# A change to a kernel

A Trainium2 kernel in raw Bass. Each change is traced through the code before it is run; then its result is given, and at the end why.

## The inputs

From the reference program:

~~~python
D_MODEL = 1024
BATCH = 1
SEQ = 2048
DEPTH = 2
DEC_BATCH = 8
DEC_SEQ = 4
PAST_LEN = 2048
PAGE_SIZE = 128
FOX_HEAD_DIM = 128
FOX_HEADS = D_MODEL // FOX_HEAD_DIM
FOX_WIDTH = FOX_HEADS * FOX_HEAD_DIM
Q_BLOCK = 128
N_MEM = 256
X_HEADS = 4
X_HEAD_DIM = 128
X_WIDTH = X_HEADS * X_HEAD_DIM
POOL_WINDOWS = (2, 4, 8, 16)
POOL_GROUPS = len(POOL_WINDOWS)
POOL_WIDTH = D_MODEL
POOL_GC = POOL_WIDTH // POOL_GROUPS
POOL_HIST = max(POOL_WINDOWS) - 1
BRANCH_WIDTH = FOX_WIDTH + X_WIDTH
FOX_IN = 3 * FOX_WIDTH + FOX_HEADS + X_WIDTH + BRANCH_WIDTH
POOL_IN = POOL_WIDTH + X_WIDTH + BRANCH_WIDTH
EPS = 1e-6
kernel_name = 'hybrid_fox_pool_memxattn_step'
_drawn_inputs = setup_inputs
def setup_inputs(seed: int = 0) -> dict:
    key = jax.random.key(seed)
    ks = jax.random.split(key, 20)
    f32 = jnp.float32
    n_pages = PAST_LEN // PAGE_SIZE
    n_used = DEC_BATCH * n_pages
    n_pool = n_used + (n_used + 3) // 4
    def nrm(k, shape, s=1.0):
        return s * jax.random.normal(k, shape, f32)
    page_table = jax.random.permutation(ks[9], n_pool)[:n_used].reshape(DEC_BATCH, n_pages).astype(jnp.int32)
    return {
        'x_prompt': nrm(ks[0], (BATCH, SEQ, D_MODEL)),
        'x_sample': nrm(ks[1], (DEC_BATCH, DEC_SEQ, D_MODEL)),
        'mem_prompt': nrm(ks[2], (BATCH, N_MEM, D_MODEL)),
        'cache_fox_k': nrm(ks[3], (n_pool, PAGE_SIZE, FOX_HEADS, FOX_HEAD_DIM)),
        'cache_fox_v': nrm(ks[4], (n_pool, PAGE_SIZE, FOX_HEADS, FOX_HEAD_DIM)),
        'cache_fox_logf': jax.nn.log_sigmoid(nrm(ks[5], (n_pool, PAGE_SIZE, FOX_HEADS)) + 4.0),
        'cache_mem_k': nrm(ks[6], (DEPTH, DEC_BATCH, N_MEM, X_HEADS, X_HEAD_DIM)),
        'cache_mem_v': nrm(ks[7], (DEPTH, DEC_BATCH, N_MEM, X_HEADS, X_HEAD_DIM)),
        'state_pool': nrm(ks[8], (DEC_BATCH, POOL_HIST, POOL_WIDTH)),
        'page_table': page_table,
        'norm_pre': 1.0 + nrm(ks[10], (DEPTH, D_MODEL), 0.1),
        'norm_post': 1.0 + nrm(ks[11], (DEPTH, D_MODEL), 0.1),
        'mem_norm': 1.0 + nrm(ks[12], (DEPTH, D_MODEL), 0.1),
        'w_mem_kv': nrm(ks[13], (DEPTH, D_MODEL, 2 * X_WIDTH), D_MODEL ** -0.5),
        'fox_w_in': nrm(ks[14], (D_MODEL, FOX_IN), D_MODEL ** -0.5),
        'fox_b_f': nrm(ks[15], (FOX_HEADS,), 0.01),
        'pool_w_in': nrm(ks[16], (D_MODEL, POOL_IN), D_MODEL ** -0.5),
        'pool_w_group': nrm(ks[17], (POOL_GROUPS, POOL_GC, POOL_GC), POOL_GC ** -0.5),
        'pool_scale': 1.0 + nrm(ks[18], (POOL_WIDTH,), 0.1),
        'w_out': nrm(ks[19], (DEPTH, BRANCH_WIDTH, D_MODEL), BRANCH_WIDTH ** -0.5),
    }
def setup_inputs(seed=0):
    import zlib
    import numpy as np
    out = dict(_drawn_inputs(seed))
    spreads = {}
    factors = {'fox_b_f': 21.467}
    for name, (base, spread) in spreads.items():
        noise = np.random.default_rng([zlib.crc32(name.encode()), seed]).standard_normal(out[name].shape)
        drawn = base * np.exp(spread * noise) if base else spread * noise
        out[name] = jnp.asarray(drawn.astype(out[name].dtype))
    for name, factor in factors.items():
        out[name] = (out[name] * factor).astype(out[name].dtype)
    return out
~~~

## The kernel

This version passes the check below. Parts that the changes do not touch are left out, as marked.

~~~python
from contextlib import ExitStack
import concourse.bass as bass
from concourse import mybir
from concourse.alu_op_type import AluOpType as ALU
F32 = mybir.dt.float32
F32R = mybir.dt.float32r
BF16 = mybir.dt.bfloat16
I32 = mybir.dt.int32
ACT = mybir.ActivationFunctionType
AX = mybir.AxisListType
ds = bass.ds
P = 128
# ... lines 13 to 15 left out
NQ = SEQ // P
DB, TN = 8, 4
NS = DB * TN
# ... lines 19 to 21 left out
FH, XH, HD = 8, 4, 128
XW = XH * HD
BW = D + XW
# ... lines 25 to 46 left out
def make_constants(nc, stack):
# ... lines 48 to 70 left out
    return dict(ident=ident, ones=ones, ones_r=ones_r, ident_b=ident_b, mask_b=mask_b), Work(1, [(0, 1)], dict(pool=pool, pe=pe))
class Work:
    def __init__(self, steps, plan, programs):
        self.steps, self.plan, self.programs = steps, plan, programs
    def due(self, at):
        for (a0, n0), (a1, n1) in zip(self.plan, self.plan[1:]):
            if at < a1:
                return n0 + max(0, int((n1 - n0) * (at - a0) / (a1 - a0)))
        return self.plan[-1][1]
# ... lines 80 to 101 left out
class Half:
    def __init__(self, states, chunks, stores, ready, token_outs=None):
        self.states, self.chunks, self.stores, self.ready, self.token_outs = states, chunks, stores, ready, token_outs
def project_pass(nc, tag, const, banks, w, halves, columns, zT, bufs, rows, works, past_gates=None):
# ... lines 106 to 122 left out
    with ExitStack() as s:
# ... lines 124 to 238 left out
        def _(dve):
            beside = Beside(works, "dve", dve)
            def split(t):
# ... lines 242 to 250 left out
            split(0)
            beside.advance(0)
            for t in range(1, FIRST):
                split(t)
            for n, t, ch, part, q, at in slots():
                if part is not None:
                    continue
                if opens(n, q) is not None:
                    split(opens(n, q))
# ... lines 260 to 262 left out
        def _(pe):
            beside = Beside(works, "pe", pe)
            beside.advance(0)
            for n, t, ch, part, q, at in slots():
# ... lines 267 to 281 left out
                if q == 0 and t % N0 == 0:
                    half(t).ready(pe, ch)
# ... lines 284 to 319 left out
def prompt_gates(nc, stack, room, const, bank, zT, f_row, bias_f, lf_prompt, cT, plan, ready, freed=()):
# ... lines 321 to 334 left out
    def sp(sp):
        for i in range(STEPS):
            if i == 0:
                for sem, v in freed:
                    sp.wait_ge(sem, v)
                ready(sp)
# ... lines 341 to 378 left out
        for i in range(STEPS):
            if i == 2:
                dve.wait_ge(f_in, 32)
                dve.wait_ge(abs_d, 1)
                nc.vector.tensor_scalar(fT[:, :], fT[:, :], b_col[:, :], 0.0, ALU.add, ALU.min).then_inc(low_d, 1)
            if i == 5:
                dve.wait_ge(low_d, 1)
                dve.wait_ge(log_d, 1)
                nc.vector.tensor_sub(fT[:, :], fT[:, :], mag[:, :]).then_inc(sub_d, 1)
            if i == 6:
                dve.wait_ge(tr_d, 1)
                nc.vector.tensor_copy(lf[:, :, :], bank[:, 0:NQ * FH].rearrange("p (n h) -> p n h", h=FH)).then_inc(lf_d, 1)
                dve.wait_ge(lf_d, 1)
                dve.wait_ge(zer, 2)
                nc.vector.tensor_copy(pad[0][:, Z:, :], lf[:, :, :]).then_inc(scan_d, 1)
            if i == 7:
                for n, step in enumerate((1, 2, 4, 8)):
                    dve.wait_ge(scan_d, n + 1)
                    nc.vector.tensor_add(pad[(n + 1) % 2][:, Z:, :], pad[n % 2][:, Z:, :],
                                         pad[n % 2][:, Z - step:Z - step + NQ, :]).then_inc(scan_d, 1)
            yield
    def pe(pe):
        for i in range(STEPS):
            if i == 6:
                pe.wait_ge(sub_d, 1)
                for n in range(NQ):
                    last = nc.tensor.transpose(bank[:, n * FH:(n + 1) * FH], fT[:, n * P:(n + 1) * P], ident[0:FH, 0:FH])
                last.then_inc(tr_d, 1)
            if ROUND0 <= i < ROUND0 + ROUNDS:
                r = i - ROUND0
                if r == 0:
                    pe.wait_ge(scan_d, 5)
                    pe.wait_ge(tri, 2)
                else:
                    pe.wait_ge(row_d, r)
                for m in range(4):
                    n = 4 * r + m
                    out = bank[0:FH, m * P:(m + 1) * P]
                    nc.tensor.matmul(out, lf[:, n, :], upto[:, :], start=True, stop=False)
                    last = nc.tensor.matmul(out, pad[0][:, Z - 1 + n, :], ones[:, :], start=False, stop=True)
                last.then_inc(ct_d, 1)
            yield
    return Work(STEPS, plan, dict(sp=sp, pool=pool, pe=pe, act=act, dve=dve))
def fox_attention(nc, const, banks, zT, cT, bT, v_out, staging, output):
    ident, ones_r, ident_b, mask_b = (const[n] for n in ("ident", "ones_r", "ident_b", "mask_b"))
    QB, NB, LAG, CK = 2, 3, 2, 4
    QW, CC = QB * P, 512
    NCH = NQ // QB
    NS_, NJ = FH * NQ, FH * NCH
    pieces = [(q + 4) // 4 for q in range(NQ)] * FH
    first = [sum(pieces[:n]) for n in range(NS_ + 1)]
    S_BANKS, T_BANKS = banks[0:4], banks[4:6]
    OUT = [(banks[6 + n][:, 0:QW], banks[6 + n][:, QW:2 * QW]) for n in range(2)]
    with ExitStack() as s:
        c = Core(nc, s, "fa")
        raws = [staging[:, n, :].rearrange("p (u c) -> p u c", u=2) for n in range(2)]
        q_hi, q_lo = (c.sb(n, [P, SEQ], F32R) for n in ("q_hi", "q_lo"))
        k_hi, k_lo = (c.sb(n, [P, 2, SEQ], F32R) for n in ("k_hi", "k_lo"))
        v = c.sb("v", [P, 2, SEQ])
        c_bc, decay = c.sb("c_bc", [P, SEQ]), c.sb("decay", [P, SEQ])
        sc = c.sb("sc", [P, NB, SEQ])
        pT = c.sb("pT", [P, 2, NQ, QW])
        gate, mix = c.sb("gate", [P, 2, QW]), c.sb("mix", [P, 2, QW])
        mx, nm = c.sb("mx", [P, NB, 4]), c.sb("nm", [P, NB])
        rs, rr = c.sb("rs", [P, 2, QB]), c.sb("rr", [P, 2, QB])
        dg = c.sb("dg", [P, QB, P])
        dg_hi, dg_lo = (c.sb(n, [P, QB, P], F32R) for n in ("dg_hi", "dg_lo"))
        raw_in = [[c.sem(f"{n}_loaded{u}") for u in range(2)] for n in "qk"]
        v_in = [[c.sem(f"v{u}_loaded{ch}") for ch in range(CK)] for u in range(2)]
        hi_d, lo_d = [c.sem(f"{n}_hi_done") for n in "qk"], [c.sem(f"{n}_lo_done") for n in "qk"]
        c_in, dec_d = c.sem("c_loaded"), c.sem("decay_ready")
        g_in, mix_out = ([c.sem(f"{n}{u}") for u in range(2)] for n in ("gate_loaded", "mix_stored"))
        last_head = NCH * (FH - 1)
        def output_ready(sp):
            sp.wait_ge(mix_out[last_head % 2], 16 * (last_head // 2 + 1))
            for n in range(2):
                sp.wait_ge(lo_d[n], CK * FH)
        s_done, s_used, nm_d, p_done = (c.sem(n) for n in ("scores_done", "scores_used", "maxima_ready", "exp_done"))
        t_done, tc_d, rr_d = (c.sem(n) for n in ("p_transposed", "pT_copied", "row_inverse_ready"))
        dg_d, dgl_d, r_done, o_done = (c.sem(n) for n in ("diagonals_made", "diagonals_split", "inverse_spread", "pv_done"))
# ... lines 459 to 465 stand in the diff
                yield (x, x if x < NS_ else None, x - LAG if LAG <= x < NS_ + LAG else None,
                       divmod(x - LAG - QB, QB) if LAG + QB <= x < NS_ + LAG + QB else None,
                       pair(LAG), pair(LAG + 2 * QB))
        def splits(x):
            if x < 0:
                return [(n, 0, ch) for ch in range(CK) for n in range(2)] if x == -1 else []
            out = []
            for n in range(2):
                h, rest = divmod(x - 4 - n, NQ)
                if rest % 4 == 0 and 1 <= h + 1 < FH:
                    out.append((n, h + 1, rest // 4))
            return out
        def part(n, h, ch):
            cols = slice(CC * ch, CC * (ch + 1))
            return (slice(None), cols) if n == 0 else (slice(None), h % 2, cols)
        def parts(qs, qt):
            return max(pieces[qs] if qs is not None else 0, pieces[qt] if qt is not None else 0)
        @block.sync
        def _(sp):
            def load(n, h, ch):
                i = CK * h + ch
                if i >= 2:
                    sp.wait_ge(lo_d[n], i - 1)
                src = zT[n * D + h * P:n * D + (h + 1) * P, CC * ch:CC * (ch + 1)]
                sp.dma_start(raws[n][:, i % 2, :], src).then_inc(raw_in[n][i % 2], 16)
            def load_v(h, ch):
                if h >= 2:
                    sp.wait_ge(o_done, NCH * (h - 1))
                to = v[:, h % 2, CC * ch:CC * (ch + 1)].rearrange("p (n d) -> p n d", d=P)
                src = v_out[4 * ch:4 * ch + 4, :, h:h + 1, :].rearrange("n p o d -> p n (o d)")
                sp.dma_start(to, src).then_inc(v_in[h % 2][ch], 16)
            def decays(h):
                if h:
                    sp.wait_ge(dec_d, CK * h)
                sp.dma_start(c_bc[:, :], cT[h, :].partition_broadcast(P)).then_inc(c_in, 16)
            def gates(J):
                h, j = divmod(J, NCH)
                if J >= 2:
                    sp.wait_ge(mix_d, J - 1)
                sp.dma_start(gate[:, J % 2, :], zT[3 * D + XW + h * P:3 * D + XW + (h + 1) * P, QW * j:QW * (j + 1)]).then_inc(g_in[J % 2], 16)
            def store(J):
                h, j = divmod(J, NCH)
                sp.wait_ge(mix_d, J + 1)
                sp.dma_start(bT[h * P:(h + 1) * P, QW * j:QW * (j + 1)], mix[:, J % 2, :]).then_inc(mix_out[J % 2], 16)
            for n in range(2):
                load(n, 0, 0)
            decays(0)
            load_v(0, 0)
            for ch in range(1, CK):
                for n in range(2):
                    load(n, 0, ch)
                load_v(0, ch)
            for ch in range(2):
                for n in range(2):
                    load(n, 1, ch)
            for ch in range(CK):
                load_v(1, ch)
            for J in range(2):
                gates(J)
            beside = Beside(ahead, "sp", sp)
            for x, qs, qt, product, jr, jm in steps():
                for n, h, ch in splits(x - 1) if x else []:
                    i = CK * h + ch + 2
                    if i < CK * FH:
                        load(n, i // CK, i % CK)
                if qs is not None and qs % NQ == NQ - 2 and qs // NQ + 1 < FH:
                    decays(qs // NQ + 1)
                h, ch = divmod(x - LAG - 2 * QB - 1, NQ)
                if 1 <= h < FH - 1 and ch % 2 == 0 and ch // 2 < CK:
                    load_v(h + 1, ch // 2)
                if jm is not None:
                    store(jm)
                    if jm + 2 < NJ:
                        gates(jm + 2)
                beside.advance(x)
            beside.rest()
            for u in range(2):
                sp.wait_ge(mix_out[u], 16 * NJ // 2)
        @block.gpsimd
        def _(pool):
            def split(n, h, ch):
# ... lines 547 to 550 left out
            for n, h, ch in splits(-1):
                if n:
                    split(n, h, ch)
            for x, qs, qt, _, J, jm in steps():
                if J is not None:
                    pool.wait_ge(rr_d, J + 1)
                    nc.gpsimd.tensor_tensor(dg[:, :, :], ident[:, :].unsqueeze(1).broadcast_to([P, QB, P]),
                                            rr[:, J % 2, :].unsqueeze(2).broadcast_to([P, QB, P]), ALU.mult).then_inc(dg_d, 1)
# ... lines 559 to 565 left out
                for n, h, ch in splits(x):
                    if n:
                        split(n, h, ch)
        @block.tensor
        def _(pe):
            for x, qs, qt, product, _, _ in steps():
                n_parts = max(1, parts(qs, qt))
                for p in range(n_parts):
# ... lines 574 to 591 left out
                    if product is not None:
                        J, half = product
                        h, j = divmod(J, NCH)
                        n_keys = QB * (j + 1) // 2
# ... lines 596 to 598 left out
                        for n in (n_keys * half + y for y in shared):
                            if n == 0:
                                if J >= 2:
                                    pe.wait_ge(mix_d, J - 1)
                                pe.wait_ge(tc_d, first[QB * (J + 1)])
                            if n % 4 == 0:
                                pe.wait_ge(v_in[h % 2][n // 4], 16 * (h // 2 + 1))
                            c0 = max(0, n - QB * j) * P
                            last = nc.tensor.matmul(OUT[J % 2][0][:, c0:QW], v[:, h % 2, n * P:(n + 1) * P], pT[:, J % 2, n, c0:QW],
                                                    start=(n == 0), stop=(n == QB * (j + 1) - 1))
                            if n == QB * (j + 1) - 1:
# ... lines 610 to 625 left out
        def _(act):
            def split(n, h, ch):
# ... lines 628 to 634 left out
            for n, h, ch in splits(-1):
                split(n, h, ch)
            beside = Beside(ahead, "act", act)
            for x, qs, qt, _, _, _ in steps():
                if qt is not None:
                    q, J = qt % NQ, qt // QB
                    for p in range(pieces[qt]):
                        g, a = first[qt] + p, qt % QB
# ... lines 643 to 648 left out
                if qs is not None:
                    J, w = qs // QB, (qs % NQ + 1) * P
# ... lines 651 to 653 left out
                    nc.scalar.activation(sc[:, qs % NB, 0:w], sc[:, qs % NB, 0:w], ACT.Exp, bias=nm[:, qs % NB:qs % NB + 1],
                                         accum_out=rs[:, J % 2, qs % QB:qs % QB + 1]).then_inc(p_done, 1)
                for n, h, ch in splits(x):
                    split(n, h, ch)
# ... lines 658 to 660 left out
        def _(dve):
            def split(n, h, ch):
# ... lines 663 to 667 left out
            for n, h, ch in splits(-1):
                if n == 0:
                    split(n, h, ch)
            n_dec = 0
            beside = Beside(ahead, "dve", dve)
            for x, qs, qt, _, jr, jm in steps():
# ... lines 674 to 703 left out
                if jr is not None:
                    dve.wait_ge(p_done, QB * (jr + 1))
# ... lines 706 to 708 left out
                for n, h, ch in splits(x):
                    if n == 0:
                        split(n, h, ch)
                beside.advance(x)
            beside.rest()
def memory_rows(nc, stack, room, tag, const, banks, mem, layers, plan):
# ... lines 715 to 729 left out
    wh_d, wl_d, k_d, ev = (c.sem(n) for n in ("w_hi_done", "w_lo_done", "k_done", "copied"))
# ... lines 731 to 838 left out
    return Work(len(steps), plan, dict(sp=sp, pe=pe, act=act, dve=dve)), [(out, 16 * NT * len(layers)) for out in out_d]
def norm_rows(nc, stack, room, tag, const, banks, tiles, hold, gain, plan):
# ... lines 841 to 930 left out
    return Work(STEPS, plan, dict(sp=sp, pe=pe, act=act, dve=dve)), lambda pe, n: pe.wait_ge(lo_d, 2 * n)
def memory_attention(nc, stack, room, tag, const, banks, zT, xq_row, gate_row, bT, k_mem, v_mem, plan, ready, freed=()):
    ident = const["ident"]
    NT = NM // P
    NCH, NU, NPAIR = NQ // 4, XH * NQ // 4, XH * NQ // 2
# ... lines 936 to 965 left out
    def sp(sp):
        for i, pair, tr, u_q, u_g, u_o, u_m, u_s in steps():
# ... lines 968 to 972 left out
            for U in ([0, 1] if i == 0 else [u_q] if u_q is not None and u_q >= 2 else []):
                h, cols = at(U)
                if U == NU // 2:
                    ready(sp)
# ... lines 977 to 1122 left out
    return Work(STEPS, plan, dict(sp=sp, pool=pool, pe=pe, act=act, dve=dve)), [(m, 16 * NU // 2) for m in mix_out]
def memory_sample(nc, stack, room, tag, const, banks, zT, q_row, gate_row, bT, k_mem, v_mem, plan, ready, freed=()):
# ... lines 1125 to 1146 left out
    def sp(sp):
        row = lambda r0: zT[r0:r0 + XW, cols].rearrange("(h p) n -> p h n", p=P)
        for i in range(STEPS):
            if i == 0:
                for sem, v in freed:
                    sp.wait_ge(sem, v)
                ready(sp)
# ... lines 1154 to 1174 left out
    def pe(pe):
        for i in range(STEPS):
# ... lines 1177 to 1191 left out
            if b is not None:
                pe.wait_ge(k_in[b % 2], 16 * (b // 2 + 1))
                for t, copied in enumerate((ka_d, kv_d)):
                    if b:
                        pe.wait_ge(copied, b)
# ... lines 1197 to 1272 left out
                dve.wait_ge(s_done, b + 1)
                nc.vector.tensor_reduce(nm[:, b:b + 1], S_BANK[b % 2], axis=AX.X, op=ALU.max, negate=True).then_inc(nm_d, 1)
            b = batch(i, 2)
            if b is not None:
                dve.wait_ge(p_d, b + 1)
                nc.vector.reciprocal(rr[:, b:b + 1], rs[:, b:b + 1]).then_inc(rr_d, 1)
            yield
    return Work(STEPS, plan, dict(sp=sp, pool=pool, pe=pe, act=act, dve=dve)), [(out_d, 16)]
class Output:
    NK, T, WR, BR = BW // P, NQ + 1, 3, 3
    def __init__(self, nc, stack, tag, bT, w, gain, x_prompt, x_sample, y_prompt, y_sample, kept):
        self.nc, self.stack, self.bT, self.w, self.gain, self.kept = nc, stack, bT, w, gain, kept
        self.tiles = [(t * P, P, x_prompt[t * P:(t + 1) * P, :], y_prompt[t * P:(t + 1) * P, :]) for t in range(NQ)]
        self.tiles.append((SEQ, NS, x_sample, y_sample))
        c = self.c = Core(nc, stack, tag)
        self.w_in = [c.sem(f"w_loaded{u}") for u in range(self.WR)]
        self.b_in, self.x_in, self.y_out = ([c.sem(f"{n}{u}") for u in range(2)] for n in ("b_loaded", "x_loaded", "y_stored"))
        self.g_in, self.whi_d, self.wlo_d, self.bhi_d, self.blo_d = (c.sem(n) for n in (
            "gain_loaded", "w_hi_done", "w_lo_done", "b_hi_done", "b_lo_done"))
        self.mm, self.sq_d, self.ms_d, self.rt_d, self.ri_d = (c.sem(n) for n in (
            "multiplied", "sumsq_done", "meansq_done", "root_done", "rinv_done"))
        self.yn_d, self.yx_d = c.sem("y_normed"), c.sem("y_ready")
        self.order = [("b", 0), ("w", 0), ("b", 1)] + [("w", k) for k in range(1, self.NK)] + [("b", 2)]
        self.early = self.order[:2 + kept] if kept else []
        self.ahead_loads = self.order[:2 + kept + self.WR] if kept else []
        self.w_raw = c.sb("w_raw", [P, self.WR, D])
        self.b_raw = [c.sb("b_raw0", [P, self.NK, P])]
        self.w_parts, self.b_parts = [], []
        if kept:
            self.w_parts.append([c.sb(f"{n}_kept", [P, kept, D], F32R) for n in ("w_hi", "w_lo")])
            self.b_parts += [[c.sb(f"{n}{u}", [P, self.NK, P], F32R) for n in ("b_hi", "b_lo")] for u in range(2)]
    def allocate(self):
        c = self.c
        self.w_parts.append([c.sb(n, [P, self.NK - self.kept, D], F32R) for n in ("w_hi", "w_lo")])
        self.b_parts += [[c.sb(f"{n}{u}", [P, self.NK, P], F32R) for n in ("b_hi", "b_lo")] for u in range(len(self.b_parts), self.BR)]
        self.b_raw.append(c.sb("b_raw1", [P, self.NK, P]))
        self.x, self.y = c.sb("x", [P, 2, D]), c.sb("y", [P, 2, D])
        self.g_bc = c.sb("g_bc", [P, D])
        self.ss, self.st = c.sb("ss", [P, 2, 2]), c.sb("st", [P, 2, 4])
    def weights(self, k):
        if k < self.kept:
            return [t[:, k, :] for t in self.w_parts[0]]
        return [t[:, k - self.kept, :] for t in self.w_parts[-1]]
    def slot(self, t):
        return 0 if self.kept and t == 1 else t % 2
    def loads(self, t):
        return sum(1 for n in range(t + 1) if self.slot(n) == self.slot(t))
    def load(self, sp, kind, n):
        if kind == "b":
            col, rows = self.tiles[n][0:2]
            same = [t for t in range(n) if self.slot(t) == self.slot(n)]
            if same:
                sp.wait_ge(self.blo_d, same[-1] + 1)
            sp.dma_start(self.b_raw[self.slot(n)][:, :, 0:rows],
                         self.bT.rearrange("(k p) n -> p k n", p=P)[:, :, col:col + rows]).then_inc(self.b_in[self.slot(n)], 16)
        else:
            if n >= self.WR:
                sp.wait_ge(self.wlo_d, n - self.WR + 1)
            sp.dma_start(self.w_raw[:, n % self.WR, :], self.w[n * P:(n + 1) * P, :]).then_inc(self.w_in[n % self.WR], 16)
    def high(self, act, kind, n):
        nc = self.nc
        if kind == "b":
            rows = self.tiles[n][1]
            act.wait_ge(self.b_in[self.slot(n)], 16 * self.loads(n))
            if n >= self.BR:
                act.wait_ge(self.mm, 2 * (n - self.BR) + 2)
            nc.scalar.copy(self.b_parts[n % self.BR][0][:, :, 0:rows], self.b_raw[self.slot(n)][:, :, 0:rows]).then_inc(self.bhi_d, 1)
        else:
            act.wait_ge(self.w_in[n % self.WR], 16 * (n // self.WR + 1))
            nc.scalar.copy(self.weights(n)[0], self.w_raw[:, n % self.WR, :]).then_inc(self.whi_d, 1)
    def low(self, dve, kind, n):
        nc = self.nc
        if kind == "b":
            rows = self.tiles[n][1]
            hi, lo = self.b_parts[n % self.BR]
            dve.wait_ge(self.bhi_d, n + 1)
            nc.vector.tensor_tensor(lo[:, :, 0:rows], self.b_raw[self.slot(n)][:, :, 0:rows], hi[:, :, 0:rows].bitcast(F32),
                                    ALU.subtract).then_inc(self.blo_d, 1)
        else:
            hi, lo = self.weights(n)
# ... lines 1353 to 1373 stand in the diff
        x, y, g_bc, ss, st = self.x, self.y, self.g_bc, self.ss, self.st
        x_in, y_out, g_in, wlo_d, blo_d = self.x_in, self.y_out, self.g_in, self.wlo_d, self.blo_d
        mm, sq_d, ms_d, rt_d, ri_d, yn_d, yx_d = self.mm, self.sq_d, self.ms_d, self.rt_d, self.ri_d, self.yn_d, self.yx_d
        block = self.stack.enter_context(nc.Block())
        def bank(t, half):
            return banks[2 * (t % 4) + half]
        @block.sync
        def _(sp):
            for kind, n in self.order[len(self.ahead_loads):]:
                self.load(sp, kind, n)
            sp.dma_start(g_bc[:, :], self.gain.partition_broadcast(P)).then_inc(g_in, 16)
            for t, (col, rows, src, dst) in enumerate(tiles):
                if t >= 2:
                    sp.wait_ge(yx_d, t - 1)
                    p_rows, p_dst = tiles[t - 2][1], tiles[t - 2][3]
                    sp.dma_start(p_dst, y[0:p_rows, t % 2, :]).then_inc(y_out[t % 2], 16)
                sp.dma_start(x[0:rows, t % 2, :], src).then_inc(x_in[t % 2], 16)
                if t + 3 < T:
                    self.load(sp, "b", t + 3)
            for t in (T - 2, T - 1):
                sp.wait_ge(yx_d, t + 1)
                sp.dma_start(tiles[t][3], y[0:tiles[t][1], t % 2, :]).then_inc(y_out[t % 2], 16)
            for u in range(2):
                sp.wait_ge(y_out[u], 16 * len(tiles[u::2]))
        @block.tensor
        def _(pe):
            def products(t, half, k):
                cols = slice(half * 512, (half + 1) * 512)
                bh, bl = (b[:, k, :] for b in self.b_parts[t % BR])
                w_hi, w_lo = (wk[:, cols] for wk in self.weights(k))
                nc.tensor.matmul(bank(t, half)[:, :], bh, w_hi, start=(k == 0), stop=False)
                nc.tensor.matmul(bank(t, half)[:, :], bl, w_hi, start=False, stop=False)
                last = nc.tensor.matmul(bank(t, half)[:, :], bh, w_lo, start=False, stop=(k == NK - 1))
                if k == NK - 1:
                    last.then_inc(mm, 1)
            for k in range(NK):
                pe.wait_ge(wlo_d, k + 1)
                for t in range(2):
                    if k == 0:
                        pe.wait_ge(blo_d, t + 1)
                    for half in range(2):
                        products(t, half, k)
            for t in range(2, T):
                pe.wait_ge(blo_d, t + 1)
                for half in range(2):
                    if t >= 4:
                        pe.wait_ge(yn_d, 2 * (t - 4) + half + 1)
                    for k in range(NK):
                        products(t, half, k)
        @block.scalar
        def _(act):
            for kind, n in self.order[len(self.early):]:
                self.high(act, kind, n)
            for t, (col, rows, _, _) in enumerate(tiles):
                u = t % 2
                if t >= 2:
                    act.wait_ge(y_out[u], 16 * (t // 2))
                for half in range(2):
                    act.wait_ge(mm, 2 * t + half + 1)
                    nc.scalar.activation(y[0:rows, u, half * 512:(half + 1) * 512], bank(t, half)[0:rows, :], ACT.Square,
                                         accum_out=ss[0:rows, u, half:half + 1]).then_inc(sq_d, 1)
                act.wait_ge(ms_d, 2 * t + 2)
                nc.scalar.activation(st[0:rows, u, 2:3], st[0:rows, u, 1:2], ACT.Sqrt).then_inc(rt_d, 1)
                if t + 3 < T:
                    self.high(act, "b", t + 3)
        @block.vector
        def _(dve):
            for kind, n in self.order[len(self.early):]:
                self.low(dve, kind, n)
            dve.wait_ge(g_in, 16)
            for t, (col, rows, _, _) in enumerate(tiles):
                u = t % 2
                dve.wait_ge(sq_d, 2 * t + 2)
                nc.vector.tensor_tensor(st[0:rows, u, 0:1], ss[0:rows, u, 0:1], ss[0:rows, u, 1:2], ALU.add).then_inc(ms_d, 1)
                dve.wait_ge(ms_d, 2 * t + 1)
                nc.vector.tensor_scalar(st[0:rows, u, 1:2], st[0:rows, u, 0:1], 1.0 / D, EPS, ALU.mult, ALU.add).then_inc(ms_d, 1)
                dve.wait_ge(rt_d, t + 1)
                nc.vector.reciprocal(st[0:rows, u, 3:4], st[0:rows, u, 2:3]).then_inc(ri_d, 1)
                dve.wait_ge(ri_d, t + 1)
                for half in range(2):
# ... lines 1454 to 1459 left out
                if t + 3 < T:
                    self.low(dve, "b", t + 3)
def sample_gates(nc, stack, room, const, banks, zT, f_row, bias_f, past, lf_sample, sufT, cnew, plan, ready, freed):
# ... lines 1463 to 1465 left out
    after = c.sb("after", [P, P])
# ... lines 1467 to 1469 left out
    f, mag, low, b_col = c.sb("f", [FH, NS]), c.sb("mag", [FH, NS]), c.sb("low", [FH, NS]), c.sb("b_col", [FH, 1])
# ... lines 1471 to 1477 left out
    def sp(sp):
        for i in range(STEPS):
            if i == 0:
                for sem, v in freed:
                    sp.wait_ge(sem, v)
                ready(sp)
# ... lines 1484 to 1520 left out
    def dve(dve):
        for i in range(STEPS):
            if i == 1:
                dve.wait_ge(f_in, 32)
                nc.vector.tensor_scalar(low[:, :], f[:, :], b_col[:, :], 0.0, ALU.add, ALU.min).then_inc(low_d, 1)
                dve.wait_ge(low_d, 1)
                dve.wait_ge(act_d, 3)
                nc.vector.tensor_sub(f[:, :], low[:, :], mag[:, :]).then_inc(lf_d, 1)
# ... lines 1529 to 1569 left out
    return Work(STEPS, plan, dict(sp=sp, pool=pool, pe=pe, act=act, dve=dve)), [(out_d, 16 * (2 + TN))]
def sample_fox(nc, stack, room, const, banks, zT, gate_row, bT, cache_k, cache_v, page_table, sufT, cnew, v_new, plan, ready, tokens_ready, freed):
# ... lines 1572 to 1623 left out
    def sp(sp):
        row = lambda r0: zT[r0:r0 + D, cols].rearrange("(h p) n -> p h n", p=P)
        for i in range(STEPS):
            s = i - LEAD
            if i == 0:
# ... lines 1629 to 1631 left out
                ready(sp)
# ... lines 1633 to 1692 left out
    def pe(pe):
        for i in range(STEPS):
# ... lines 1695 to 1725 left out
            if 0 <= s < NPG:
                pe.wait_ge(k_in[s % KR], 16 * (s // KR + 1))
                for n, copied in enumerate((ka_d, kv_d)):
                    if s:
                        pe.wait_ge(copied, s)
# ... lines 1731 to 1835 left out
    return Work(STEPS, plan, dict(sp=sp, pool=pool, pe=pe, act=act, dve=dve)), [(out_d, 16)]
def pool_mixing(nc, stack, tag, const, banks, zT, state, w_group, scale, bT, state_prompt, state_sample, plan, first_ready, u_ready, gate_ready, freed):
# ... lines 1838 to 1866 left out
    before = [sum(levels[:n]) for n in range(NU + 1)]
# ... lines 1868 to 2099 left out
    return Work(STEPS, plan, dict(sp=sp, pool=pool, pe=pe, act=act, dve=dve))
def decoder_step(nc, ins, outs):
# ... lines 2102 to 2108 left out
    def scratch(name, shape):
        return nc.dram_tensor(name, shape, F32, kind="Internal").ap()
# ... lines 2111 to 2116 left out
    with ExitStack() as s:
# ... lines 2118 to 2126 left out
        def norms(l, stack, room, xp, xs, states0, states1, plan, freed=()):
# ... lines 2128 to 2130 left out
            work, done = norm_rows(nc, stack, room, f"n{l}", const, banks[2:8], tiles, NQ // 2 + 1, norm_pre[l], plan)
            need = [-(-(at + width) // P) for at, width in CHUNKS[0]]
            return work, lambda pe, ch: done(pe, need[ch]), lambda pe, ch: done(pe, len(tiles))
        def prompt_rows(stack, room, plan):
            return memory_rows(nc, stack, room, "mk", const, banks[2:8], mem_prompt.rearrange("a m d -> (a m) d"),
                               [(mem_norm[l], w_mem_kv[l], *mems[l]) for l in range(2)], plan)
        def sample_memory(l, stack, room, z, q_row, gate_row, plan, ready, freed=()):
            def page(cache):
                return lambda b: cache[l][b].rearrange("t h d -> t (h d)")
            return memory_sample(nc, stack, room, f"sm{l}", const, banks[2:8], z, q_row, gate_row, bT,
                                 page(cache_mem_k), page(cache_mem_v), plan, ready, freed)
        def prompt_memory(l, stack, room, z, q_row, gate_row, plan, ready, freed=()):
            return memory_attention(nc, stack, room, f"ma{l}", const, banks[2:8], z, q_row, gate_row, bT, *mems[l], plan, ready, freed)
        def columns(col0, row0, n, func):
            return [(col0 + i * P, row0 + i * P, func, P, None) for i in range(n)]
        with ExitStack() as s0:
# ... lines 2147 to 2155 left out
            def heads_out(half):
                parts = [(0, 4, P), (4 * P, 4, P)] + ([] if half else [(HALF, 1, NS)])
                block0 = half * NQ // 2
                return parts, dict(k=(block0, fox_k_p, fox_k_s), v=(block0, fox_v_p, fox_v_s))
# ... lines 2160 to 2219 left out
def kernel(**inputs):
# ... lines 2221 to 2225 left out
    for name in _INS:
        a = _np.ascontiguousarray(inputs[name])
        arrays[f"in_{name}"] = a
        ins.append(nc.dram_tensor(f"in_{name}", a.shape, mybir.dt.from_np(a.dtype), kind="ExternalInput").ap())
    outs = [nc.dram_tensor(f"out_{i}", shape, F32, kind="ExternalOutput").ap() for i, shape in enumerate(_OUTS)]
# ... lines 2231 to 2233 left out
~~~

## The check

Each version is built for the chip and then run in the instruction-level simulator with its race detector on. The run must end, and the outputs must be finite and agree with the reference within bounds. A version can fail by a data race, a semaphore race, a deadlock, NaN or inf, wrong values, a read of memory that it has not written, or a refusal by the build. The simulator fills memory that was never written with NaN and refuses most reads of bytes that still belong to an earlier tile. The race detector takes semaphore waits and drains, with what follows from them, as order. Queue order serves between TensorE's matmuls and transposes, except in the row-tile case below; on another engine it does not order a compute instruction's write after an earlier compute instruction's read, whatever the distance. It also counts as data races, when nothing orders them, two engines on one PSUM bank and 32-partition quadrant, reads included; two matmuls from different row tiles of one tiling mode into one bank and quadrant; and two Pool instructions in which different Q7 cores both read or both write the same 16 partitions, the cores being counted from each operand's start partition. A wait on an engine's compute instruction covers its earlier compute instructions. Most reads of SBUF or PSUM bytes last written under another tensor's name are refused, padding included.

## Change 1, to the kernel above

~~~diff
--- before.py
+++ after.py
@@ -459,7 +459,7 @@
         gr_d, mix_d = c.sem("gate_scaled"), c.sem("mix_ready")
         block = s.enter_context(nc.Block())
         his, los = (q_hi, k_hi), (q_lo, k_lo)
-        ahead = [output.ahead([(NS_ - 9, 0), (NS_ + LAG + 2 * QB, len(output.early))], output_ready)]
+        ahead = [output.ahead([(NS_ - 10, 0), (NS_ - 9, 1), (NS_ + LAG + 2 * QB, 6)], output_ready)]
         def steps():
             for x in range(NS_ + LAG + 2 * QB + 1):
                 pair = lambda lag: (x - lag) // QB if x >= lag and (x - lag) % QB == 0 and (x - lag) // QB < NJ else None
@@ -1353,21 +1353,28 @@
             dve.wait_ge(self.whi_d, n + 1)
             nc.vector.tensor_tensor(lo, self.w_raw[:, n % self.WR, :], hi.bitcast(F32), ALU.subtract).then_inc(self.wlo_d, 1)
     def ahead(self, plan, ready):
+        b0, b1, w = ("b", 0), ("b", 1), [("w", k) for k in range(self.kept + self.WR)]
+        loaded = {0: [b0, w[0], w[1], w[2]], 3: [b1, w[3]], 4: [w[4]]}
+        copied = {1: [b0, w[0]], 2: [w[1]], 4: [b1]}
+        split = {2: [b0, w[0]], 3: [w[1]], 5: [b1]}
         def sp(sp):
-            ready(sp)
-            for i in range(len(self.early)):
-                for kind, n in self.ahead_loads[i:i + 1] if i + 1 < len(self.early) else self.ahead_loads[i:]:
+            for i in range(6):
+                if i == 0:
+                    ready(sp)
+                for kind, n in loaded.get(i, []):
                     self.load(sp, kind, n)
                 yield
         def act(act):
-            for kind, n in self.early:
-                self.high(act, kind, n)
+            for i in range(6):
+                for kind, n in copied.get(i, []):
+                    self.high(act, kind, n)
                 yield
         def dve(dve):
-            for kind, n in self.early:
-                self.low(dve, kind, n)
+            for i in range(6):
+                for kind, n in split.get(i, []):
+                    self.low(dve, kind, n)
                 yield
-        return Work(len(self.early), plan, dict(sp=sp, act=act, dve=dve))
+        return Work(6, plan, dict(sp=sp, act=act, dve=dve))
     def run(self, banks):
         nc, tiles, NK, T, BR = self.nc, self.tiles, self.NK, self.T, self.BR
         self.allocate()
~~~

### Trace

1. The diff, hunk by hunk.
   - `ahead = [output.ahead(...)]`: the plan goes from (NS_-9, 0), (NS_+LAG+2*QB, len(early)) to (118, 0), (119, 1), (134, 6), with NS_ = FH*NQ = 128, LAG = 2, QB = 2.
   - `Output.ahead`: new tables `loaded`, `copied` and `split` place loads (sp), high parts (act) and low parts (dve) in six steps. They touch `w_raw`, `b_raw[0]`, the kept `w_parts`, `b_parts`, and `w_in`, `b_in`, `whi_d`, `wlo_d`, `bhi_d`, `blo_d`.
   - `ready(sp)` moves inside the loop at i == 0, and Work gets 6 steps.

2. When do the steps fall? `due` gives 0 for at ≤ 118. From 119 it gives 1 + int(5*(at-119)/15). So 119:1, 122:2, 125:3, 128:4, 131:5, and 134 returns the last entry, 6. x runs to 134. Before, the first step fell at 123 (int(4*4/15) = 1). The `Beside` body is left out; its calls are `advance(x)` and `rest()`. Step 0 is taken at x=119, step 1 at 122, 2 at 125, 3 at 128, 4 at 131, 5 at 134.

3. Do the tables match what `run` assumes? `run` skips `order[:len(early)]` for high and low, and `order[:len(ahead_loads)]` for loads. `kept` is set in left-out lines. With kept = 2, early = b0, w0, b1, w1 and ahead_loads = b0, w0, b1, w1, w2, w3, w4. `loaded` holds exactly those seven, and `copied` and `split` hold exactly those four. `w` has kept+WR = 5 entries, so `w[4]` exists. Another kept would break this.
   Space limits kept from above. The large fox tiles per partition are q 16, k 32, v 16, c_bc and decay 16, sc 24, pT 32, gate and mix 4, dg 3 KiB, together 143 KiB. Output adds w_raw 12, b_raw0 6, b_parts 24, and 8 KiB per kept slice. kept = 3 gives 209 KiB before constants, above the roughly 208 KiB usable under the Trainium skill's SBUF page, if `staging` is a view of an Output tile. kept = 2 gives 201 KiB. Values below 2 are not excluded by space, but the seven loads and four splits form a whole prefix only for 2.

4. Can sp block itself, since `ready` now comes at x=119 instead of 123? last_head = 8*7 = 56, so the wait is mix_out[0] ≥ 16*29. `jm` = pair(6) gives J=56 at x=118, and `store(jm)` precedes `beside.advance(x)`. Even J from 0 to 56 are 29 stores, so the 29th is issued one x before the wait. A plan one store earlier would have hung; this one does not.

5. The other half of `output_ready`: lo_d[n] ≥ 32. For n=0 the last split is x-4 = 96+12, x=112; for n=1 it is x=113. Their loads are issued at or before those steps. dve passes x=112 before mixing J=56 near x=118. Pool at 113 needs only earlier work. All fox q/k loads are issued by then, the last `load_v` is at x-7 = 102 (x=109), and the last `decays` is at qs=110. sp withholds nothing that an engine at x ≤ 118 needs. Closed.

6. Are later fox loads starved? `gates(58)` goes out at x=118 and `gates(59)` at x=120, after the wait. J=57 is mixed near x=120 with `gates(57)` from x=116. No engine needs gates(59) to finish J=56.

7. Does early loading overwrite staging? `raws` are two 1024-wide slices; q/k chunks pass through them. If they are slots 0 and 1 of `w_raw`, the loads of w0 and w1 now come at x=119. lo_d ≥ 32 on both n orders them after the last low subtraction, which itself reads a high part made by act from the same raw bytes. w2 goes to slot 2 at x=119, formerly in the last step. The printed `fox_attention` uses only `staging[:, n, :]` for n = 0, 1, so slot 2 has no fox reader shown.

8. Does b0 read bT columns not yet stored? Tiles 0 and 1 cover columns 0 to 255. The last head's j=0 block is J=56, whose columns are 0:256, and its store is awaited. For earlier heads, are the odd-parity stores (mix_out[1]) a gap? The odd J cover columns from 256 upwards (j odd), because NCH = 8 is even. Columns 0:256 come from J = 8h, all even, and all 29 complete. The memory rows of bT are not written by this block's only side work. Closed.

9. The chain by hand.
   - sp 119: b0 (b_in[0]→16), w0, w1, w2 (w_in[0..2]→16); n < WR, no wait.
   - act 122: b0 waits b_in[0] ≥ 16, bhi_d→1; w0 waits w_in[0] ≥ 16, whi_d→1.
   - act 125: w1 waits w_in[1] ≥ 16, whi_d→2. dve 125: b0 and w0 low, blo_d→1, wlo_d→1.
   - dve 128: w1 low, wlo_d→2. sp 128: b1 has slot 0, `same` = [0], waits blo_d ≥ 1; w3 waits wlo_d ≥ 1.
   - sp 131: w4 waits wlo_d ≥ 2. act 131: b1 waits b_in[0] ≥ 32, bhi_d→2.
   - dve 134: b1 low waits bhi_d ≥ 2, blo_d→2.
   Every wait points to the same or an earlier x on another engine. act and sp both act at 131, but act needs sp's step at 128. No cycle.

10. Can two DMAs in flight share a semaphore and satisfy a wait wrongly? The Trainium skill's DMA page warns of that. w3 shares w_in[0] with w0, but is issued after wlo_d ≥ 1, which follows whi_d ≥ 1 and hence act's wait for 16. w4 and w1 go the same way through wlo_d ≥ 2. b1 and b0 go through blo_d ≥ 1. Never two in flight. For mix_out[0], store 58 comes at x=122, after `ready`, so the wait is tighter than before.

11. Are buffers overwritten before their readers finish? b1 overwrites b_raw0 after blo_d ≥ 1; dve's low read waited bhi_d, so act's read is covered too. w3 and w4 are covered likewise. The parts written are b_parts[0], b_parts[1] and kept slices 0 and 1, each once; PE reads them in the later block after `wlo_d` and `blo_d`. Counter order holds: within w it is 0, 1 and within b 0, 1, so interleaving w1 before b1 changes no count.

12. Does `run` carry on correctly? sp starts at w5, waiting wlo_d ≥ 3, given by dve's w2. act starts at w2 (w_in[2] ≥ 16, already loaded), then w3 (w_in[0] ≥ 32) and w4. b2 load: `same` = [0, 1], waits blo_d ≥ 2. It matches.

13. Stalls at the tail: sp at x=128 waits for dve's x=125, which needs act's 122 and sp's 119. Fox dependencies up to x=125 need sp only up to x=124: `store(58)` at 122, `gates(59)` at 120, `gates(61)` at 124. sp's own last store, J=63, is at x=132. `rest()` has nothing left on any engine.

14. Weighing. The riskiest new access is the load of w0 to w2 and b0 at x=119, four steps earlier. It is closed by `store(jm)` at x=118 standing before `beside.advance(x)`, and by the two waits in `output_ready`. What remains open is the hidden value of `kept` and the `Beside` body. The forecast is that the version passes.

Verdict before the run: it passes the check (chance of passing: 90 in 100).

### Result

The version passed the check. It also gave the right result on a Trainium2 chip.

## Why change 1 passed

A near version deadlocked:

~~~text
DeadlockException: Deadlock detected!
simulate(): machine quiescent with 42 timeline(s) still parked — deadlock:
  core 0 I-18861: parked on SemWait { wait: SyncWait { sync_type: semaphore, id: 141, ant_name: Some("mix_stored0_fa"), wait_mode: sem_ge_imm, wait_value: Some(464), wait_reg: None }, receive_overhead_ns: 0 }
  core 0 I-19338: parked on SemWait { wait: SyncWait { sync_type: semaphore, id: 149, ant_name: Some("row_inverse_ready_fa"), wait_mode: sem_ge_imm, wait_value: Some(5), wait_reg: None }, receive_overhead_ns: 35 }
[cut]
~~~

From that version to this one:

~~~diff
--- before.py
+++ after.py
@@ -460,5 +460,5 @@
         block = s.enter_context(nc.Block())
         his, los = (q_hi, k_hi), (q_lo, k_lo)
-        ahead = [output.ahead([(NS_ - 9, 1), (NS_ + LAG + 2 * QB, 6)], output_ready)]
+        ahead = [output.ahead([(NS_ - 10, 0), (NS_ - 9, 1), (NS_ + LAG + 2 * QB, 6)], output_ready)]
         def steps():
             for x in range(NS_ + LAG + 2 * QB + 1):
~~~

The easiest break is the moment sp meets `ready(sp)`, which now stands inside step 0. `output_ready` waits for `16 * (last_head // 2 + 1)`, that is 16*29 = 464, on mix_out[0], and only sp's own `store(jm)` raises it. The 29th even store, J=56, is issued at x=118. The anchor `(NS_ - 10, 0)` makes `due` return 0 up to 118 and 1 at 119, after that store.

The near version lacks the anchor. For every at < 134 `due` returns 1 + `max(0, ...)`, and the clamp turns the negative term before 119 into 0, so one step is due already at x=0. The message shows a wait on `mix_stored0_fa` for 464: sp is parked there before storing anything. Its preloads include `gates(0)` and `gates(1)` only, so the mixing starves. The other park, `row_inverse_ready_fa` at 5, is Pool's `rr_d` wait for J=4, likely a consequence. The rule comes from the code: `due` clamps to the first point's count, not to zero, and an engine must issue the stores it waits for first. The message confirms it.

The trace in hindsight. The forecast was right. Steps 2 and 4 decided it: 0 up to 118, 1 at 119, and the 29th store at x=118 ahead of `beside.advance(x)`. One detail is false: step 14 says that the loads of w0 to w2 and b0 come four steps earlier, but under the old plan only b0 fell at x=123, w0 fell at x=127, and w1 and w2 at x=134. The waits that close the access are the same, so the forecast stands. The trace did not say why the leading zero point is needed, though step 4's "A plan one store earlier would have hung" states the danger the near version met. Steps 2 and 13 rested on the left-out `Beside` body, step 3 on the hidden `kept`, step 7 on how `staging` is laid out, and step 8 on who writes the memory rows of bT. The pass removes the doubts that these break the check; the correct chip run agrees but proves no ordering.

To carry over. When a piecewise plan decides when side work with a blocking first step starts, evaluate the plan below its first point as well, and check that the waiting engine has already issued every store it waits for.
